# A change to a kernel

A Trainium2 kernel in Tile. Each change is traced through the code before it is run; then its result is given, and at the end why.

## The inputs

From the reference program:

~~~python
D_MODEL = 1024
BATCH = 1
SEQ = 256
DEPTH = 2
HEAD_DIM = 64
EPS = 1e-6
S5_WIDTH = 256
S5_GROUP = 16
S5_GROUPS = S5_WIDTH // S5_GROUP
S5_STATE = 64
CONV_WIDTH = D_MODEL - S5_WIDTH
CONV_HEADS = CONV_WIDTH // HEAD_DIM
CONV_K = 3
IN_EVEN = S5_WIDTH + 3 * CONV_WIDTH
MOBA_HEADS = 4
NSA_HEADS = 12
NSA_KV_HEADS = 2
NSA_GROUP = NSA_HEADS // NSA_KV_HEADS
MOBA_W = MOBA_HEADS * HEAD_DIM
NSA_W = NSA_HEADS * HEAD_DIM
KV_W = NSA_KV_HEADS * HEAD_DIM
IN_ODD = 3 * MOBA_W + NSA_W + 6 * KV_W + 3 * NSA_HEADS
MOBA_BLOCK = 256
MOBA_TOPK = 3
CMP_BLOCK = 32
CMP_STRIDE = 16
CMP_HIDDEN = 256
SEL_BLOCK = 64
SEL_TOPK = 8
WINDOW = 512
Q_BLOCK = 64
FORCED_SCORE = 1e4
N_GROUPS = 4
EXPERTS_PER_GROUP = 4
N_EXPERTS = N_GROUPS * EXPERTS_PER_GROUP
EXPERT_TOPK = 2
EXPERT_FF = 256
kernel_name = 'hybrid_s5_conv_moba_nsa_hmoe'
~~~

The reference program's inputs, by name, type and shape:

~~~text
x: float32 [1, 256, 1024]
ev_norm_mix: float32 [1, 1024]
ev_w_in: float32 [1, 1024, 2560]
ev_w_out: float32 [1, 1024, 1024]
s5_lam_re: float32 [1, 16, 64]
s5_lam_im: float32 [1, 16, 64]
s5_log_dt: float32 [1, 16]
s5_b_re: float32 [1, 16, 64, 16]
s5_b_im: float32 [1, 16, 64, 16]
s5_c_re: float32 [1, 16, 16, 64]
s5_c_im: float32 [1, 16, 16, 64]
s5_d: float32 [1, 256]
s5_w_glu: float32 [1, 256, 256]
conv_w: float32 [1, 3, 768]
conv_b: float32 [1, 768]
od_norm_mix: float32 [1, 1024]
od_w_in: float32 [1, 1024, 2340]
od_w_out: float32 [1, 1024, 1024]
moba_q_norm: float32 [1, 64]
moba_k_norm: float32 [1, 64]
nsa_q_norm: float32 [1, 64]
nsa_kcmp_norm: float32 [1, 64]
nsa_ksel_norm: float32 [1, 64]
nsa_kwin_norm: float32 [1, 64]
cmp_pe_k: float32 [1, 32, 64]
cmp_w1_k: float32 [1, 2048, 256]
cmp_w2_k: float32 [1, 256, 64]
cmp_pe_v: float32 [1, 32, 64]
cmp_w1_v: float32 [1, 2048, 256]
cmp_w2_v: float32 [1, 256, 64]
moe_norm: float32 [2, 1024]
moe_w_group: float32 [2, 1024, 4]
moe_b_group: float32 [2, 4]
moe_w_expert: float32 [2, 1024, 16]
moe_b_expert: float32 [2, 16]
moe_w_gate: float32 [2, 16, 1024, 256]
moe_w_up: float32 [2, 16, 1024, 256]
moe_w_down: float32 [2, 16, 256, 1024]
~~~

## The kernel

This version passes the check below. Parts that the changes do not touch are left out, as marked.

~~~python
import math
from contextlib import ExitStack
import concourse.bass as bass
import concourse.tile as tile
from concourse import mybir
from concourse._compat import with_exitstack
F32 = mybir.dt.float32
F32R = mybir.dt.float32r
BF = mybir.dt.bfloat16
I32 = mybir.dt.int32
AF = mybir.ActivationFunctionType
OP = mybir.AluOpType
AX = mybir.AxisListType
EPS = 1e-6
RND = 12582912.0
LOG2E = 1.4426950408889634
LN2H, LN2L = 0.693359375, -2.12194440e-4
EXPC = (1 / 720, 1 / 120, 1 / 24, 1 / 6, 0.5, 1.0, 1.0)
NEG = -1e30
P = 128
_CST = {}
_SML = {}
_S5 = {}
def _table(d, items):
    o = 0
    for n, w in items:
        d[n] = (o, w)
        o += w
    return o
NCST = _table(_CST, [("tri", 128), ("iota", 64), ("cmask", 128), ("m01", 32), ("blk", 128), ("rep", 192), ("bm", 6),
                     ("least", 16), ("sel", 20)])
NSM0 = 8 * 3 + 12 + 32 + 128
NSML = _table(_SML, [("ldt", 8), ("lr", 8), ("li", 8), ("trig", 12), ("gcol", 32), ("ident", 128),
# ... lines 34 to 36 left out
EV_SPLIT = 'vvvvvvvvvvvvvvvvvvvv'
EV_STEPS = '0000000001111111111221111000'
EV_CONV = 'vvvvvv'
OD_SPLIT = 'vvvvvvvvvvvvvvppvvpppvvppppppppppppp'
OD_ORDER = 'T0 S3 C1 M3 E2 Q V-1 D'
EV_OUT_POOL = ()
OD_OUT_POOL = (1, 3, 5, 9, 11, 13)
OD_WAIT = {1: 3, 3: 3, 4: 2, 5: 3, 6: 1, 7: 3}
FIX = 6
OD_SLABS = [(0, 512), (512, 292), (804, 512), (1316, 512), (1828, 512)]
@with_exitstack
def tile_trunk(ctx: ExitStack, tc: tile.TileContext, x, cst, sml, s5c, ev_w_in, ev_w_out, od_w_in, od_w_out,
# ... lines 49 to 51 left out
    cpool = ctx.enter_context(tc.tile_pool(name="consts", bufs=1))
    ring = ctx.enter_context(tc.tile_pool(name="ring", bufs=10))
    big = ctx.enter_context(tc.tile_pool(name="big", bufs=1))
    psum = ctx.enter_context(tc.tile_pool(name="psum", bufs=2, space=bass.MemoryType.PSUM))
    def ps(tag, shape, dt=F32):
        return psum.tile(shape, dt, name=tag, tag=tag, bufs={"acc": 3, "mm": 2, "tp": 2, "o": 1}[tag])
    ctx.enter_context(tc.manual_schedule())
    h = big.tile([P, 2, 1024], F32, name="h")
    S = cpool.tile([P, NSML], F32, name="sml")
    C = cpool.tile([P, NCST], F32, name="cst")
    sy.dma_start(S[:, :NSM0], sml[:, :NSM0])
    def load_x(f):
        v = slice(f * 512, (f + 1) * 512)
        sy.dma_start(h[:, :, v], x[:, v].rearrange("(t p) n -> p t n", p=P))
    load_x(0)
    def cs(n):
        o, w = _CST[n]
        return C[:, o:o + w]
    def sm(n):
        o, w = _SML[n]
        return S[:, o:o + w]
    ident = sm("ident")
    zero = cpool.tile([P, P], BF, name="zero")
    ve.memset(zero, 0.0)
    spare = cpool.tile([P, 1], F32, name="spare")
    ve.memset(spare, 1.0)
    gcol = sm("gcol").rearrange("p (i c) -> p i c", i=4)
    def slab():
        return ring.tile([P, 2048], F32, name="slab")
    def load_ev(i, parts=1):
        out = []
        for k in range(2):
            s = slab().rearrange("p (i n) -> p i n", i=2)
            n = 2 // parts
            for m in range(parts):
                o = 4 * i + 2 * k + m * n
                sy.dma_start(s[:, m * n:(m + 1) * n], ev_w_in[o:o + n].rearrange("i p n -> p i n"))
                if o == 0:
                    load_x(1)
            out += [s[:, m].rearrange("p (c n) -> p c n", c=8) for m in range(2)]
        return out
    def load_od(i):
        off, n = OD_SLABS[i]
        out = []
        for k in range(2):
            s = slab()[:, :4 * n]
            sy.dma_start(s, bass.AP(tensor=od_w_in.tensor, offset=od_w_in.offset + off * 1024 + k * 4 * n,
                                    ap=[[8 * n, P], [1, 4 * n]]))
            out.append(s.rearrange("p (c n) -> p c n", c=4))
        return out
    def load_out(src):
        out = []
        for k in range(4):
            s = slab().rearrange("p (c n) -> p c n", c=2)
            sy.dma_start(s, src[k * 2 * P:(k + 1) * 2 * P, :].rearrange("(c p) n -> p c n", p=P))
            out += [s[:, 0], s[:, 1]]
        return out
    def expert(w, l, e):
        return w[l, e] if isinstance(e, int) else w[l, bass.ds(e, 1)].rearrange("o a b -> (o a) b")
    def load_expert(l, e, s=None):
        return [load_half(l, e, m, slab() if s is None else s[m]) for m in range(2)]
    def load_half(l, e, m, s):
        v = s.rearrange("p (k c n) -> p k c n", k=2, c=4)
        for k, w in enumerate((w_gate, w_up)):
            sy.dma_start(v[:, k], expert(w, l, e).rearrange("(p c) f -> p c f", c=8)[:, 4 * m:4 * m + 4])
        return v
    def load_down(l, es):
        out = []
        for e in es:
            s = slab().rearrange("p (c n) -> p c n", c=2)
            sy.dma_start(s, expert(w_down, l, e).rearrange("(p c) d -> p c d", c=2))
            out.append(s)
        return out
    MAGIC = float(0x5F3759DF)
    half = [slice(0, 64), slice(64, 128)]
    def rsq2(pool, y, v, shape, eng=None):
        e = eng or ve
        t = [pool.tile(list(shape), F32, name=f"rsq{i}_{len(shape)}_{shape[-1]}", bufs=2) for i in range(2)]
        e.tensor_scalar(y.bitcast(I32), v.bitcast(I32), -0.5, MAGIC, op0=OP.mult, op1=OP.add)
        e.tensor_scalar(t[0], v, -0.5, None, op0=OP.mult)
        for _ in range(3):
            e.tensor_tensor(t[1], y, y, op=OP.mult)
            e.tensor_tensor(t[1], t[1], t[0], op=OP.mult)
            if eng:
                e.tensor_scalar(t[1], t[1], 1.5, None, op0=OP.add)
                e.tensor_tensor(y, t[1], y, op=OP.mult)
            else:
                e.scalar_tensor_tensor(y, t[1], 1.5, y, op0=OP.add, op1=OP.mult)
    def sumsq(ss, t):
        junk = big.tile([P, 1024], BF, name="junk")
        ac.activation(junk, h[:, t], AF.Square, accum_out=ss[:, t:t + 1])
    def rstd(ss, eng=None):
        rs = big.tile([P, 2], F32, name="rs", bufs=2)
        (eng or ve).tensor_scalar(ss, ss, 1.0 / 1024, EPS, op0=OP.mult, op1=OP.add)
        rsq2(big, rs, ss, (P, 2), eng)
        return rs
    def root_rstd(ss, rs):
        e = [big.tile([P, 2], F32, name=f"rt{i}", bufs=2) for i in range(2)]
        ve.scalar_tensor_tensor(ss[:, 0], ss[:, 1], 1.0 / 1024, ss[:, 0], op0=OP.mult, op1=OP.add)
        ac.activation(e[0], ss[:, 0], AF.Sqrt)
        yield
        ve.reciprocal(rs, e[0])
        ve.tensor_tensor(e[1], rs, rs, op=OP.mult)
        ve.scalar_tensor_tensor(e[1], e[1], -0.5, ss[:, 0], op0=OP.mult, op1=OP.mult)
        ve.scalar_tensor_tensor(rs, e[1], 1.5, rs, op0=OP.add, op1=OP.mult)
    def new_ss():
        return big.tile([P, 2], F32, name="ss", bufs=2)
    def split(hi, lo, src, eng=None):
        ac.activation(hi, src, AF.Copy)
        (eng or ve).tensor_tensor(lo, src, hi.bitcast(F32), op=OP.subtract)
    def copy(i, o, s):
        if i % 2:
            ac.activation(o, s, AF.Copy)
        else:
            ve.tensor_copy(o, s)
    def col(v, c):
        return v[:, c * P:(c + 1) * P]
    def h_T(i):
        xh = big.tile([P, 8, 256], F32R, name="xh")
        xl = big.tile([P, 8, 256], F32R, name="xl")
# ... lines 172 to 188 left out
    def warm(n):
        p = ps("tp", [P, 512])
        for _ in range(n):
            pe.matmul(p.rearrange("p (a n) -> p a n", a=4), zero, zero[:, None, :].to_broadcast([P, 4, P]), start=True,
                      stop=True)
    def late_consts():
        nonlocal identb, trib, cmaskb, onesb, wr
        identb = cpool.tile([P, P], BF, name="identb")
        po.tensor_copy(identb, ident)
        trib = cpool.tile([P, P], BF, name="trib")
        po.tensor_copy(trib, cs("tri"))
        cmaskb = cpool.tile([P, P], BF, name="cmaskb")
        po.tensor_copy(cmaskb, cs("cmask"))
        onesb = cpool.tile([P, P], BF, name="onesb")
# ... lines 203 to 209 left out
    def even():
        with tc.tile_pool(name="even", bufs=1, reuse_waits="tile") as sp:
            order = [("u", 0), ("u", 1)] + [(k, j) for j in range(6) for k in ("xc", "gc", "gb")]
            W, slabs = {}, {}
            def weights(i):
                if i < 20:
                    wh = sp.tile([P, 8, P], F32R, name="w", bufs=6)
                    wl = sp.tile([P, 8, P], F32R, name="w", bufs=6)
                    W[i] = [wh, wl]
                    if i:
                        parts(i, 0, 8)
            def parts(i, a, b):
                wh, wl = W[i][:2]
                split(wh[:, a:b], wl[:, a:b], slabs[i // 4][i % 4][:, a:b], po if EV_SPLIT[i] == 'p' else ve)
# ... lines 224 to 238 left out
            def mm(i, c0, c1):
                if c0 == 0:
                    W[i].append(ps("mm" if i > 1 else "acc", [P, 256]))
                wh, wl, p = W[i]
                for n, (a, b) in enumerate(((wh, xh), (wh, xl), (wl, xh))):
                    for c in range(c0, c1):
                        pe.matmul(p, a[:, c], b[:, c], start=(c == 0 and n == 0), stop=(c == 7 and n == 2))
                return p
# ... lines 247 to 260 left out
            rB = sp.tile([P, 2, 256], F32, name="rB")
            yh = big.tile([P, 8, 256], F32R, name="yh")
            yl = big.tile([P, 8, 256], F32R, name="yl")
            uT = sp.tile([P, 2, 256], F32, name="uT")
            z = sp.tile([P, 258], F32, name="z")
# ... lines 266 to 271 left out
            for i, (k, j) in enumerate(order):
# ... lines 273 to 288 left out
                elif k == "xc":
                    st["xc"] = sp.tile([P, 256], F32, name="xc")
                    tt(st["xc"], p, rB[:, 1], op=OP.mult)
                elif k == "gc":
                    tt(z[:, 2:], p, st["xc"], op=OP.mult)
                    cv = sp.tile([P, 256], F32, name="cv")
# ... lines 295 to 300 left out
                else:
                    y = sp.tile([P, 256], F32, name="yb", tag="xc")
                    tt(y, p, st["cv"], op=OP.mult)
                    split(yh[:, 2 + j], yl[:, 2 + j], y)
                if i == 17:
                    dense = Dense(lambda: sp.tile([P, 1024], F32R, name="w", bufs=6), 1024,
# ... lines 307 to 315 left out
    class Dense:
        def __init__(s, alloc, n, units, yh, yl, pool):
            s.alloc, s.n, s.units, s.yh, s.yl, s.pool, s.W, s.done = alloc, n, units, yh, yl, pool, {}, 0
        def weights(s, k):
            while s.done < min(k, len(s.units)):
                _, v, o = s.units[s.done]
                wh, wl = s.alloc(), s.alloc()
                ac.activation(wh, v[:, o:o + s.n], AF.Copy)
                (po if s.done in s.pool else ve).tensor_tensor(wl, v[:, o:o + s.n], wh.bitcast(F32), op=OP.subtract)
                s.W[s.done] = wh, wl
                s.done += 1
        def mm(s, i, t, acc, first, last, fs=None):
            c = s.units[i][0]
            wh, wl = s.W[i]
            for m, (a, b) in enumerate(((s.yh, wh), (s.yl, wh), (s.yh, wl))):
                for f in fs or range(s.n // 512):
                    pe.matmul(acc[t, f], a[:, c, t * P:(t + 1) * P], b[:, f * 512:(f + 1) * 512],
                              start=(first and m == 0), stop=(last and m == 2))
# ... lines 334 to 350 left out
        def add(s, t, f, acc):
            o = s.units[-1][2] if s.n == 512 else f * 512
            v = h[:, t, o:o + 512]
            ve.tensor_tensor(v, v, acc[t, f], op=OP.add)
            if not t or o < 512:
                half_sum(t, o // 512)
            if not t and o:
                x_in["xh"] = big.tile([P, 2, 8, P], F32R, name="xhm", tag="xh")
                first_part(0)
    class S5:
        def __init__(s, sp):
            s.sp = sp
        def first(s):
            sp = s.sp
            s.T = T = lambda n, shape=(P, 8), dt=F32: sp.tile(list(shape), dt, name=n)
# ... lines 366 to 412 left out
        def load(s):
            s.cw = s.sp.tile([P, NS5], F32, name="s5c")
            sy.dma_start(s.cw, s5c)
            s.glu = s.cw[:, _S5["glu"][0]:][:, :_S5["glu"][1]]
        def prep(s):
            T = s.T
# ... lines 419 to 426 left out
            W = T("s5W", (P, 4, 8))
# ... lines 428 to 473 left out
            def cmul(o, a, b):
                tt(y1, a, b2(b[:, 0]), op=OP.mult)
                tt(y2, a, b2(b[:, 1]), op=OP.mult)
                tt(o[:, 0], y1[:, 0], y2[:, 1], op=OP.subtract)
                tt(o[:, 1], y1[:, 1], y2[:, 0], op=OP.add)
# ... lines 479 to 487 left out
            w12 = s.sp.tile([P, 2, 4, 8, 16], F32, name="s5w", tag="s5X")
# ... lines 489 to 501 left out
            E = T("s5E", (P, 2, 8, 64))
# ... lines 503 to 531 left out
            s.Oc = Oc = s.sp.tile([P, 4, 2, 8, 16], F32, name="s5Oc", tag="s5Bc")
# ... lines 533 to 536 left out
        def shuffle(s, uT):
            sp = s.sp
            s.uT = uT
            uS = sp.tile([P, 2, 4, 64], F32, name="uS")
            ve.tensor_copy(uS, uT.rearrange("p i (c s) -> p i s c", s=4))
            s.u4 = u4 = sp.tile([P, 9, 64], F32, name="u4")
            ve.memset(u4[:, 8], 0.0)
            for k in range(4):
                for m in range(4):
                    sy.dma_start(u4[32 * k:32 * k + 32, m:8:4], uS[32 * m:32 * m + 32, :, 3 - k])
        def spread(s, v, i):
            Z = s.Z[i % 2]
            for q in range(2):
                sl, o = slice(64 * q, 64 * q + 64), slice(16 * q, 16 * q + 16)
                copy(1, Z[sl, :, :, o].rearrange("p r a h -> p (r a) h"), v[sl].rearrange("p r a h -> p (r a) h"))
            return Z
        def steps(s, yh, yl):
# ... lines 554 to 556 left out
            def rows(r):
                for q in range(2):
                    sl, o = slice(64 * q, 64 * q + 64), slice(16 * q, 16 * q + 16)
                    copy(q, s.Bk[sl, :, :, o], s.Bc[sl, :, r].rearrange("p k a h -> p a k h"))
# ... lines 561 to 581 left out
            D = sp.tile([P, 2, 8, 64], F32, name="s5D", tag="s5Bk")
            t12 = sp.tile([P, 2, 2, 8, 64], F32, name="s5t", tag="s5ET")
# ... lines 584 to 587 left out
            Z = [s.spread(s.Bc[:, l], l) for l in range(2)]
            yield
            pk = [ps("tp", [P, 4, P]) for _ in range(2)]
            def lag(l):
                for i in range(2):
                    f = lambda v: v[:, 4 * i:4 * i + 4].rearrange("p a h -> p (a h)")
                    pe.matmul(pk[i][:, l], f(Z[l][:, 0]), f(Cb[:, 0]), start=True, stop=False)
                    pe.matmul(pk[i][:, l], f(Z[l][:, 1]), f(Cb[:, 1]), start=False, stop=True)
# ... lines 596 to 619 left out
            X = T("s5X", (P, 2, 8, 65))
# ... lines 621 to 628 left out
            Z = [s.spread(s.Oc[:, t], t) for t in range(2)]
# ... lines 630 to 632 left out
            def out(t):
                for i in range(2):
                    for r in range(2):
                        for m in range(4):
                            sl = slice(32 * m, 32 * m + 32)
                            pe.matmul(p[i][sl, t], Z[t][:, r, 4 * i + m], X[:, r, 4 * i + m, 0:64],
                                      start=False, stop=True, skip_group_check=True, tile_position=(0, 32 * m))
# ... lines 640 to 647 left out
            for t in (2, 3):
                out(t)
            yT = sp.tile([P, 2, 256], F32, name="s5yT", tag="uS")
            for i in range(2):
                ac.activation(yT[:, i].rearrange("p (c t) -> p t c", t=4), p[i], AF.Gelu_apprx_tanh)
            yield
            glu = s.glu.rearrange("p (k m) -> p k m", k=2)
            for m in range(2):
                p = ps("tp", [P, 256])
                for k in range(2):
                    pe.matmul(p, glu[:, k, m * P:(m + 1) * P], yT[:, k], start=(k == 0), stop=(k == 1))
                sg = sp.tile([P, 256], F32, name="s5g", tag=f"s5Z{m}")
                ac.activation(sg, p, AF.Sigmoid)
                tt(sg, sg, yT[:, m], op=OP.mult)
                split(yh[:, m], yl[:, m], sg)
            yield
    def odd():
        with tc.tile_pool(name="odd", bufs=1, reuse_waits="tile") as sp:
            T = lambda n, shape, dt=F32, bufs=1, tag=None: sp.tile(list(shape), dt, name=n, bufs=bufs, tag=tag or n)
            tt, ts, tr, stt = ve.tensor_tensor, ve.tensor_scalar, ve.tensor_reduce, ve.scalar_tensor_tensor
            gk_m, gkc, gks, gkw = [sm("gain")[:, i:i + 1] for i in (1, 3, 4, 5)]
            slabs = {0: load_od(0), 2: load_od(2)}
            w1 = []
            for src in (cw1k, cw1v):
                w1.append([])
                for k in range(2):
                    s = slab().rearrange("p (j n) -> p j n", j=8)
                    sy.dma_start(s, src[k * 1024:(k + 1) * 1024, :].rearrange("(j p) n -> p j n", p=P))
                    w1[-1].append(s)
            slabs[1] = load_od(1)
            jobs = []
            def work():
                for j in list(jobs):
                    if next(j, jobs) is jobs:
                        jobs.remove(j)
            pieces = [(0, 0, 256), (0, 256, 256), (1, 0, 292), (2, 0, 256), (2, 256, 256), (3, 0, 256), (3, 256, 256),
                      (4, 0, 256), (4, 256, 256)]
            order = (0, 1, 3, 2, 4, 5, 7, 6, 8)
            W, acc, after = {}, {}, {}
            wtile = lambda: T("w", (P, 584), F32R, 7)
            nq = 0
            def prep(q):
                if q < 36:
                    s, o, n = pieces[order[q // 4]]
                    if s not in slabs:
                        slabs[s] = load_od(s)
                    v = slabs[s][q % 4 // 2][:, 2 * (q % 2):2 * (q % 2) + 2, o:o + n]
                    w = [wtile()[:, :2 * n].rearrange("p (c n) -> p c n", c=2) for _ in range(2)]
                    split(w[0], w[1], v, po if OD_SPLIT[q] == 'p' else ve)
                    W[q] = w
            def quantum():
                nonlocal nq
                if nq < 36:
                    q, nq = nq, nq + 1
                    i, c0 = order[q // 4], 2 * (q % 4)
                    prep(q + 2)
                    n = pieces[i][2]
                    if c0 == 0:
                        if n > 256:
                            acc[i] = [ps("acc", [P, 512])[:, :n] for _ in range(2)]
                        else:
                            p = ps("mm", [P, 2, 256])
                            acc[i] = [p[:, t] for t in range(2)]
                    wh, wl = W.pop(q)
                    for m, (a, b) in enumerate(((xh, wh), (xh, wl), (xl, wh))):
                        for k in range(2):
                            for t in range(2):
                                pe.matmul(acc[i][t], a[:, c0 + k, t * P:(t + 1) * P], b[:, k],
                                          start=(c0 + k == 0 and m == 0 and (n > 256 or t == 0)),
                                          stop=(c0 + k == 7 and m == 2), skip_group_check=True)
                    if c0 == 6:
                        jobs.append(after[i])
                work()
            def quanta(n):
                for _ in range(n):
                    quantum()
            fl = big.tile([P, 2, 16, 64], F32, name="fl", tag="yh")
            po.memset(fl, 0.0)
            ss = new_ss()
            prep(0)
            xh, xl, more = h_T(1)
            for c in more:
                if c:
                    quantum()
                else:
                    prep(1)
                if c < 4:
                    sumsq(ss, c // 2)
            rs = rstd(ss, po)
            heads = lambda v: v.rearrange("p (h d) -> p h d", h=4)
            def head_rms(i):
                sq = T("sq", (P, 2, 4, 64), tag="hn", bufs=3)
                s, r = T("hss", (P, 2, 4), bufs=2), T("hrs", (P, 2, 4), bufs=2)
                for t in range(2):
                    ac.activation(sq[:, t], heads(acc[i][t]), AF.Square, scale=rs[:, t:t + 1])
                tr(s[:, :, :, None], sq, axis=AX.X, op=OP.add)
                po.tensor_scalar(s, s, 1.0 / 64, EPS, op0=OP.mult, op1=OP.add)
                rsq2(sp, r, s, (P, 2, 4), po)
                po.tensor_tensor(r, r, rs[:, :, None].to_broadcast([P, 2, 4]), op=OP.mult)
                return r
            kS = [T(f"kS{m}", (P, 2, 2, 256), F32R) for m in range(2)]
            kmS = [T(f"kmS{m}", (P, 4, 256), F32R) for m in range(2)]
            def keys(i):
                r = head_rms(i)
                for _ in range(OD_WAIT[i]):
                    yield
                N = []
                for k in range(2):
                    n = T("hn", (P, 2, 2, 2, 64), bufs=3)
                    for t in range(2):
                        tt(n[:, t], heads(acc[i][t])[:, 2 * k:2 * k + 2, None, :].to_broadcast([P, 2, 2, 64]),
                           r[:, t, 2 * k:2 * k + 2, None, None].to_broadcast([P, 2, 2, 64]), op=OP.mult)
                    N.append(n)
                    yield
                for k in range(2):
                    p = ps("tp", [P, 2, 2, P])
                    for hd in range(2):
                        for t in range(2):
                            pe.transpose(p[:, hd, t], N[k][:, t, hd].rearrange("p c d -> p (c d)"), ident)
                    v = p.rearrange("p h t n -> p h (t n)")
                    if i == 1:
                        (o, lo), g = [s[:, :, k] for s in kS], (gks, gkw)[k]
                    else:
                        (o, lo), g = [s[:, 2 * k:2 * k + 2] for s in kmS], gk_m
                    ac.activation(o, v, AF.Copy, scale=g)
                    stt(lo, v, g, o.bitcast(F32), op0=OP.mult, op1=OP.subtract)
                    yield
            g8 = T("g8", (P, 3))
            ts(g8, sm("gain")[:, 0:3], 0.125, None, op0=OP.mult)
            qS = {}
            def queries(i):
                r = head_rms(i)
                for _ in range(OD_WAIT[i]):
                    yield
                n = T("hn", (P, 2, 4, 64), bufs=3)
                for t in range(2):
                    tt(n[:, t], heads(acc[i][t]), r[:, t, :, None].to_broadcast([P, 4, 64]), op=OP.mult)
                yield
                g = g8[:, 0:1] if i == 6 else g8[:, 2:3]
                q = T("qS", (P, 2, 2, 256), F32R, 3)
                p = ps("tp", [P, 2, 2, P])
                for j in range(2):
                    for t in range(2):
                        pe.transpose(p[:, j, t], n[:, t, 2 * j:2 * j + 2].rearrange("p h d -> p (h d)"), ident)
                v = p.rearrange("p j t n -> p j (t n)")
                for k in range(2):
                    ac.activation(q[half[k], k], v[half[k]], AF.Copy, scale=g[half[k]])
                for k in range(2):
                    stt(q[half[1 - k], k], v[half[k]], g[half[k]], q[half[k], k].bitcast(F32), op0=OP.mult,
                        op1=OP.subtract)
                qS[i] = q
                if 3 < i < 6:
                    yield
                    yield from batch(i)
            vsw, vm = T("vsw", (P, 2, 2, 128)), T("vm", (P, 2, 256))
            gates = T("gates", (P, 2, 3, 2, 6))
            def plain_values(i):
                o = vm if i == 8 else vsw.rearrange("p t b n -> p t (b n)")
                for t in range(2):
                    ac.activation(o[:, t], acc[i][t][:, 0:256], AF.Copy, scale=rs[:, t:t + 1])
                if i == 2:
                    for t in range(2):
                        ac.activation(gates[:, t].rearrange("p b k g -> p (b k g)"), acc[2][t][:, 256:292], AF.Sigmoid,
                                      scale=rs[:, t:t + 1])
                yield
            E = big.tile([P, 2048], F32, name="early", tag="yl")
            kd = E[:, 0:1024].rearrange("p (t h a d) -> p t h a d", t=2, h=4, a=2)
            w2c = E[:, 1024:1280].rearrange("p (c i n) -> p c i n", c=2, i=2)
            hid, hT = E[:, 1280:1536], E[:, 1536:1792].rearrange("p (c n) -> p c n", c=2)
            kc, kn = E[:, 1792:1920], E[0:64, 1920:2048].rearrange("p (c n) -> p c n", c=2)
            pev = sm("pe").rearrange("p (i j) -> p i j", i=2)
            w2 = sm("w2").rearrange("p (i c n) -> p i c n", i=2, c=2)
            po.tensor_copy(w2c, w2.rearrange("p i c n -> p c i n"))
            kcS, vpad = T("kcS", (P, 224), F32R), T("vpad", (96, 2, 6, 64))
            po.memset(kcS.bitcast(F32), 0.0)
            def blocks(i):
                for t in range(2):
                    ac.activation(kd[:, t], heads(acc[i][t])[:, :, None, :].to_broadcast([P, 4, 2, 64]), AF.Copy,
                                  scale=rs[:, t:t + 1])
                yield
                for i in range(2):
                    p = ps("tp", [P, 2, 2, P])
                    for hd in range(2):
                        for t in range(2):
                            pe.transpose(p[:, hd, t], kd[:, t, 2 * i + hd].rearrange("p a d -> p (a d)"), ident)
                    for r in range(2):
                        v = p[half[r]]
                        iv = bass.AP(tensor=v.tensor, offset=v.offset + r, ap=[v.ap[0], [2, 16], [256, 2], [16, 15]])
                        o = fl[half[r], i].rearrange("p s (h n) -> p s h n", h=2)[:, :, :, 0:15]
                        tt(o, iv, pev[half[r], i, :, None, None].to_broadcast([64, 16, 2, 15]), op=OP.add)
                    yield
            def compressed(ph):
                ac.activation(hid, ph, AF.Gelu_apprx_tanh)
                yield
                p = ps("tp", [P, 2, P])
                for c in range(2):
                    pe.transpose(p[:, c], hid[:, c * P:(c + 1) * P], ident)
                ve.tensor_copy(hT, p)
                yield
                p = ps("tp", [P, P])
                for c in range(2):
                    pe.matmul(p, hT[:, c], w2c[:, c].rearrange("p i n -> p (i n)"), start=(c == 0), stop=(c == 1))
                ac.activation(kc, p, AF.Copy)
                css, crs, sq = T("css", (P, 1)), T("crs", (P, 1)), T("csq", (P, 64), tag="hn", bufs=3)
                ac.activation(sq, p[:, 0:64], AF.Square, accum_out=css)
                po.tensor_scalar(css, css, 1.0 / 64, EPS, op0=OP.mult, op1=OP.add)
                rsq2(sp, crs, css, (P, 1), po)
                for _ in range(2):
                    yield
                ts(kn, kc[0:64, None, 0:64].to_broadcast([64, 2, 64]), crs[0:64], None, op0=OP.mult)
                yield
                p = ps("tp", [P, 512])
                pe.transpose(p[:, 0:64], kn.rearrange("p c d -> p (c d)"), ident[0:64, 0:64])
                rep = cs("rep").rearrange("p (h m) -> p h m", h=2)
                for hd in range(2):
                    pe.matmul(p[0:96, 128 + 128 * hd:256 + 128 * hd], rep[:, hd], kc, start=True, stop=True,
                              skip_group_check=True)
                v = p[:, 0:64].rearrange("p (h n) -> p h n", h=2)[:, :, 0:16]
                o = kcS[:, 0:64].rearrange("p (h m n) -> p h m n", h=2, m=2)
                ac.activation(o[:, :, 0], v, AF.Copy, scale=gkc)
                stt(o[:, :, 1], v, gkc, o[:, :, 0].bitcast(F32), op0=OP.mult, op1=OP.subtract)
                for hd in range(2):
                    tt(vpad[:, hd], p[0:96, None, 192 + 128 * hd:256 + 128 * hd].to_broadcast([96, 6, 64]),
                       cs("bm")[0:96, :, None].to_broadcast([96, 6, 64]), op=OP.mult)
                yield
                yield from batch(3)
            m01 = cs("m01").rearrange("p (t n) -> p t n", t=2)
            madd = T("madd", (P, 2, 16))
            ts(madd, m01, 1e30, NEG, op0=OP.mult, op1=OP.add)
            pcT = {}
            def batch(i):
                g0 = 2 * (i - 3)
                sc = T("sc", (P, 2, 2, 6, 16))
                po.memset(sc, 0.0)
                s = T("sb", (P, 2, 2, 2, 16))
                bcg = lambda m: m[:, :, None, :].to_broadcast([P, 2, 2, 16])
                for k in range(2):
                    p = ps("acc", [P, 512])
                    for t in range(2):
                        for g in range(2):
                            o = 32 * (2 * t + g)
                            pe.matmul(p[:, o:o + 192], qS[i][:, k, g, t * P:(t + 1) * P], kcS[:, 32 * k:32 * k + 192],
                                      start=True, stop=True, skip_group_check=True)
                    v = p[:, 0:128].rearrange("p (t g m n) -> p t g m n", t=2, g=2, m=2)
                    tt(s[:, k], v[:, :, :, 0], bcg(madd), op=OP.add)
                    tt(s[:, k], v[:, :, :, 1], s[:, k], op=OP.add)
                yield
                sf = s.rearrange("p k t g n -> p (k t g) n")
                cm = T("cm", (P, 8))
                tr(cm[:, :, None], sf, axis=AX.X, op=OP.max)
                tt(sf, sf, cm[:, :, None].to_broadcast([P, 8, 16]), op=OP.subtract)
                yield
                ac.activation(s, s, AF.Exp)
                yield
                for k in range(2):
                    tt(s[:, k], s[:, k], bcg(m01), op=OP.mult)
                tr(cm[:, :, None], sf, axis=AX.X, op=OP.add)
                ts(cm, cm, 1e-30, None, op0=OP.max)
                ve.reciprocal(cm, cm)
                yield
                c4 = cm.rearrange("p (k t g) -> p k t g", k=2, t=2)
                tt(c4, c4, gates[:, :, 0, :, g0:g0 + 2].rearrange("p t k g -> p k t g"), op=OP.mult)
                for k in range(2):
                    tt(sc[:, k, :, g0:g0 + 2], s[:, k], c4[:, k, :, :, None].to_broadcast([P, 2, 2, 16]), op=OP.mult)
                yield
                p = ps("tp", [P, 2, 2, P])
                for k in range(2):
                    for t in range(2):
                        pe.transpose(p[0:96, k, t], sc[:, k, t].rearrange("p g n -> p (g n)"), ident)
                v = T("pcT", (96, 2, 2 * P), bufs=2)
                ac.activation(v, p[0:96].rearrange("p k t n -> p k (t n)"), AF.Copy)
                pcT[g0] = pcT[g0 + 1] = v
            units = [(g, t, k) for g in range(6) for t, k in ((0, None), (1, 0), (1, 1))]
            units += [(g, t, None) for g in (6, 7) for t in range(2)]
            nu = len(units)
            U = [{} for _ in units]
            ready = set()
            O = {}
            def shape(u):
                g, t, k = units[u]
                if g > 5:
                    return [(0, 0), (1, 0)], 256, (t + 1) * P
                if t == 0:
                    return [(0, 0), (0, 1), (1, 0), (1, 1)], P, P
                return [(k, 0), (k, 1)], 256, 256
            def scores(u):
                g, t, hk = units[u]
                parts, w, nk = shape(u)
                i, j = (3 + g // 2, g % 2) if g < 6 else (6, g - 6)
                p = U[u]["s"] = ps("acc", [P, 512])
                for n, k in enumerate((0, 1) if hk is None else (hk,)):
                    for m in range(2):
                        if g < 6:
                            o, r = p[:, 256 * n:][:, :2 * w].rearrange("p (b n) -> p b n", b=2), kS[m][:, k, :, 0:w]
                        else:
                            o, r = p[:, 256 * n:256 * n + 256], kmS[m][:, 2 * j + k]
                        pe.matmul(o, qS[i][:, k, j, t * P:(t + 1) * P], r, start=(m == 0 and n == 0), stop=False,
                                  skip_group_check=True)
                v = p.rearrange("p (q n) -> p q n", n=w)[:, :, nk - P:nk]
                pe.matmul(v, identb, cmaskb[:, None, :].to_broadcast([P, len(parts), P]), start=False, stop=True,
                          skip_group_check=True)
            def maxima(u):
                parts, w, nk = shape(u)
                mx = U[u]["m"] = T("mx", (P, 4), bufs=3)[:, :len(parts)]
                tr(mx[:, :, None], U[u]["s"].rearrange("p (q n) -> p q n", n=w)[:, :, :nk], axis=AX.X, op=OP.max,
                   negate=True)
            def exps(u):
                parts, w, nk = shape(u)
                su, pr = T("su", (P, 4), bufs=3)[:, :len(parts)], T("pr", (P, 512), bufs=3)
                for q in range(len(parts)):
                    ac.activation(pr[:, q * nk:(q + 1) * nk], U[u]["s"][:, q * w:q * w + nk], AF.Exp,
                                  bias=U[u]["m"][:, q:q + 1], accum_out=su[:, q:q + 1])
                U[u].update(su=su, pr=pr)
            def scaled(u):
                g, t, hk = units[u]
                parts, w, nk = shape(u)
                su, pr, n = U[u]["su"], U[u]["pr"], len(parts)
                ve.reciprocal(su, su)
                if g < 6:
                    k = slice(0, 2) if hk is None else slice(hk, hk + 1)
                    v = su.rearrange("p (k b) -> p k b", b=2)
                    tt(v, v, gates[:, t, 1:3, k, g].rearrange("p b k -> p k b"), op=OP.mult)
                if n == 4:
                    v = pr.rearrange("p (q n) -> p q n", q=4)
                    tt(v, v, su[:, :, None].to_broadcast([P, 4, P]), op=OP.mult)
                else:
                    for q in range(n):
                        v = pr[:, q * nk:(q + 1) * nk]
                        ts(v, v, su[:, q:q + 1], None, op0=OP.mult)
            def turned(u):
                parts, w, nk = shape(u)
                n = len(parts) * nk
                p, pT = ps("tp", [P, 512]), T("pT", (P, 512), bufs=3)
                for c in range(n // P):
                    pe.transpose(p[:, c * P:(c + 1) * P], U[u]["pr"][:, c * P:(c + 1) * P], ident)
                ac.activation(pT[:, :n], p[:, :n], AF.Copy)
                U[u]["pT"] = pT
            def values(u):
                g, t, hk = units[u]
                if hk == 0:
                    return
                us = [u] if hk is None else [u - 1, u]
                parts, w, nk = shape(u)
                if t == 0:
                    O[g] = ps("o", [P, 256])
                o = O[g]
                ops = []
                for v in us:
                    for q, (k, b) in enumerate(shape(v)[0]):
                        for c in range(t + 1):
                            ops.append((b, c, k, U[v]["pT"][:, q * nk + c * P:q * nk + (c + 1) * P]))
                first, n = [t == 0] * 2, len(ops)
                for b, c, k, r in sorted(ops, key=lambda x: x[:3]):
                    v = vsw[:, c, b, 64 * k:64 * k + 64] if g < 6 else vm[:, c, (2 * (g - 6) + k) * 64:][:, :64]
                    pe.matmul(o[half[k], t * P:(t + 1) * P], v, r, start=first[k], stop=(g > 5), skip_group_check=True,
                              tile_position=(0, 64 * k))
                    first[k] = False
                if t == 1:
                    if g < 6:
                        for k in range(2):
                            pe.matmul(o[half[k]], vpad[:, k, g], pcT[g][:, k], start=False, stop=True,
                                      skip_group_check=True, tile_position=(0, 64 * k))
                    c = (2 + g) % 8
                    split(yh[:, c], yl[:, c], o)
                    ready.add(g)
            after.update({0: blocks(0), 1: keys(1), 7: keys(7), 2: plain_values(2), 8: plain_values(8)})
            after.update({i: queries(i) for i in (3, 4, 5, 6)})
            quanta(9)
            ph = ps("o", [P, 256])
            for j in range(16):
                for i in range(2):
                    pe.matmul(ph[half[i]], fl[:, i, j], w1[i][j // 8][:, j % 8], start=(j == 0), stop=(j == 15),
                              tile_position=(0, 64 * i))
                if j % 4 == 3:
                    work()
            jobs.append(compressed(ph))
            quanta(4)
            yh = big.tile([P, 8, 256], F32R, name="yh")
            yl = big.tile([P, 8, 256], F32R, name="yl")
            dense, nd = None, 0
            for i in range(-3, nu + 1):
                for c in OD_ORDER.split():
                    if c == 'Q':
                        quanta(3 if i == -3 else 1)
                    elif c == 'D':
                        if dense and nd < 8 and nd in ready:
                            dense.weights(nd + 3)
                            for t in range(2):
                                dense.mm(nd, t, low, nd == 0, nd == 7)
                            nd += 1
                    else:
                        j = i + int(c[1:])
                        if 0 <= j < nu:
                            dict(S=scores, C=scaled, M=maxima, E=exps, T=turned, V=values)[c[0]](j)
                if nq == 36 and not dense and not jobs:
                    wo = load_out(od_w_out)
                    dense = Dense(lambda: wtile()[:, :512], 512,
                                  [((2 + i) % 8, wo[i], o) for o in (0, 512) for i in range(8)], yh, yl,
                                  OD_OUT_POOL)
                    dense.weights(2)
                    low = {(t, 0): ps("mm", [P, 512]) for t in range(2)}
            while nd < 8:
                dense.weights(nd + 3)
                for t in range(2):
                    dense.mm(nd, t, low, nd == 0, nd == 7)
                nd += 1
            for t in range(2):
                v = h[:, t, 0:512]
                tt(v, v, low[t, 0], op=OP.add)
                half_sum(t, 0)
            high = {(t, 0): ps("acc", [P, 512]) for t in range(2)}
            dense.run(8, 16, high, 3, {}, 3, 1, router_in)
    x_in = {}
    def turn_h(t, c0, n, tag, eng):
        q = ps(tag, [P, 4, P])[:, :n]
        for c in range(n):
            pe.transpose(q[:, c], col(h[:, t], c0 + c), ident)
        copy(eng, x_in["xT"][:, c0:c0 + n, t * P:(t + 1) * P], q)
    def half_sum(t, f):
        if t + f == 0:
            x_in["ss"] = big.tile([P, 2, 2], F32, name="ssm")
        junk = big.tile([P, 1024], BF, name="junk")
        ac.activation(junk[:, :512], h[:, t, f * 512:(f + 1) * 512], AF.Square, accum_out=x_in["ss"][:, f, t:t + 1])
    def first_part(t):
        ac.activation(x_in["xh"][:, t], h[:, t].rearrange("k (c p) -> k c p", c=8), AF.Copy)
    def router_in():
        x_in["xT"] = big.tile([P, 8, 256], F32, name="xT", tag="xl")
        turn_h(0, 0, 4, "mm", 0)
    def moe(l, out_of):
        with tc.tile_pool(name=f"moe{l}", bufs=1, reuse_waits="tile") as sp:
            T = lambda n, shape, dt=F32, bufs=1: sp.tile(list(shape), dt, name=n, bufs=bufs)
            tt, ts, tr, stt = ve.tensor_tensor, ve.tensor_scalar, ve.tensor_reduce, ve.scalar_tensor_tensor
            gcl = gcol[:, 2 + l]
            Gs = T("Gs", (P, 2, 192), F32R)
            po.memset(Gs.bitcast(F32), 0.0)
            L = T("L", (P, 2, 20))
            rb = sm("rb").rearrange("p (l n) -> p l n", l=2)[:, l]
            pT = T("pT", (P, 2, P))
            xl = big.tile([P, 2, 8, P], F32R, name="xlm", tag="yh")
            def lo(t, e):
                v = h[:, t].rearrange("k (c p) -> k c p", c=8)
                e.tensor_tensor(xl[:, t], v, xh[:, t].bitcast(F32), op=OP.subtract)
            def logits(t):
                part = ps("acc", [P, P])
                for c in range(8):
                    o, g = 20 * (8 * l + c), 32 * (c % 4)
                    pe.matmul(part[g:g + 32], wr[:, o:o + 32], xT[:, c, t * P:(t + 1) * P], start=(c < 4), stop=(c > 3),
                              tile_position=(0, g))
                copy(t, pT[:, t], part)
            ss, xT, xh = x_in["ss"], x_in["xT"], x_in["xh"]
            lo(0, po)
            turn_h(0, 4, 4, "mm", 1)
            half_sum(1, 1)
            turn_h(1, 0, 4, "tp", 0)
            turn_h(1, 4, 2, "tp", 0)
            turn_h(1, 6, 2, "acc", 1)
            first_part(1)
            ve.tensor_scalar(ss[:, 0], ss[:, 0], 1.0 / 1024, EPS, op0=OP.mult, op1=OP.add)
            rs = big.tile([P, 2], F32, name="rs", bufs=2)
            root = root_rstd(ss, rs)
            next(root)
            logits(0)
            for _ in root:
                pass
            logits(1)
            for t in range(2):
                p = ps("tp", [P, 20])
                pe.matmul(p, pT[:, t], cs("sel"), start=True, stop=True)
                ve.scalar_tensor_tensor(L[:, t], p, rs[:, t:t + 1], rb, op0=OP.mult, op1=OP.add)
            gl = L[:, :, 0:4]
            el = L[:, :, 4:20].rearrange("p t (g e) -> p t g e", g=4)
            v5 = L.rearrange("p t (s i) -> p (t s) i", i=4)
            vi = v5[:, :, :, None].to_broadcast([P, 10, 4, 4])
            vj = v5[:, :, None, :].to_broadcast([P, 10, 4, 4])
            beat = T("beat", (P, 10, 4, 4))
            tt(beat, vj, vi, op=OP.subtract)
            tt(beat, beat, cs("least").rearrange("p (i j) -> p i j", i=4)[:, None].to_broadcast([P, 10, 4, 4]), op=OP.is_ge)
            rank = T("rank", (P, 2, 5, 4))
            tr(rank.rearrange("p t s i -> p (t s) i")[:, :, :, None], beat, axis=AX.X, op=OP.add)
            og = T("og", (P, 2, 4))
            ts(og, rank[:, :, 0], 0.5, None, op0=OP.is_lt)
            re = rank[:, :, 1:5]
            ogb = og[:, :, :, None].to_broadcast([P, 2, 4, 4])
            M = T("M", (P, 2, 4, 4), BF)
            for t in range(2):
                stt(M[:, t], re[:, t], 1.5, ogb[:, t], op0=OP.is_lt, op1=OP.mult)
            Mf = M.rearrange("p t g e -> p t (g e)")
            warm(7)
            pc = ps("mm", [P, 3, 16])
            pe.matmul(pc[:, 0], trib, Mf[:, 0], start=True, stop=True)
            pe.matmul(pc[:, 1], onesb, Mf[:, 0], start=True, stop=False)
            pe.matmul(pc[:, 1], trib, Mf[:, 1], start=False, stop=True)
            for t in range(2):
                pe.matmul(pc[:, 2], onesb, Mf[:, t], start=(t == 0), stop=(t == 1))
            sl = T("sl", (P, 2, 16))
            ve.scalar_tensor_tensor(sl, pc[:, 0:2], 1.0, Mf, op0=OP.add, op1=OP.mult)
            Pm = T("Pm", (P, 2, 896), F32R)
            nd = 16 - FIX
            sd, ids, Q = T("sd", (P, 2, nd)), T("ids", (P, nd), I32), T("Q", (P, nd, nd))
            slx, nmax = T("slx", (P, 2, 16)), T("nmax", (P, 1), I32)
            def places(a, b):
                n, w = b - a, 64 if a < 12 else 32
                o = 64 * a if a < 12 else 768 + 32 * (a - 12)
                for t in range(2):
                    v = sl[:, t, a:b] if a < FIX else sd[:, t, a - FIX:b - FIX]
                    tt(Pm[:, t, o:o + n * w].rearrange("p (e s) -> p e s", e=n), v[:, :, None].to_broadcast([P, n, w]),
                       cs("iota")[:, None, 0:w].to_broadcast([P, n, w]), op=OP.is_equal)
            def turned(o, v):
                x = T("turned", (P, 2, nd, nd))
                tt(x, Q[:, None].to_broadcast([P, 2, nd, nd]), v[:, :, None, :].to_broadcast([P, 2, nd, nd]), op=OP.mult)
                tr(o[:, :, :, None], x, axis=AX.X, op=OP.add)
            def arrange():
                n, key, r, b = T("n", (P, 16)), T("key", (P, nd)), T("r", (P, nd)), T("b", (P, nd))
                io = lambda i: cs("iota")[:, i:i + nd]
                ve.tensor_copy(n, pc[:, 2])
                stt(key, n[:, FIX:], 16.0, io(0), op0=OP.mult, op1=OP.add)
                x = T("order", (P, nd, nd))
                tt(x, key[:, :, None].to_broadcast([P, nd, nd]), key[:, None, :].to_broadcast([P, nd, nd]), op=OP.is_gt)
                tr(r[:, :, None], x, axis=AX.X, op=OP.add)
                ts(b, r, 3.5, 32.0, op0=OP.is_lt, op1=OP.mult)
                stt(r, b, 10.0 / 32, r, op0=OP.mult, op1=OP.add)
                tt(Q, io(3)[:, :, None].to_broadcast([P, nd, nd]), r[:, None, :].to_broadcast([P, nd, nd]), op=OP.is_equal)
                tt(x, Q, io(FIX - 1)[:, None, :].to_broadcast([P, nd, nd]), op=OP.mult)
                tr(key[:, :, None], x, axis=AX.X, op=OP.add)
                ve.tensor_copy(ids, key)
                turned(sd, sl[:, :, FIX:])
                tt(n[:, FIX:], n[:, FIX:], b, op=OP.add)
                tr(nmax, n, axis=AX.X, op=OP.max)
                ve.tensor_copy(slx, sl)
                tt(slx[:, :, FIX:], slx[:, :, FIX:], b[:, None, :].to_broadcast([P, 2, nd]), op=OP.add)
            places(0, 4)
            lo(1, ve)
            O, Gf = T("O", (P, 2, 2, 4, 4)), T("G", (P, 2, 16))
            def gate_values():
                gm, ge = T("gm", (P, 2, 1)), T("ge", (P, 2, 4))
                tr(gm, gl, axis=AX.X, op=OP.max)
                tt(ge, gl, gm.to_broadcast([P, 2, 4]), op=OP.subtract)
                for t in range(2):
                    stt(O[:, 0, t], re[:, t], 0.5, ogb[:, t], op0=OP.is_lt, op1=OP.mult)
                tt(O[:, 1], M, O[:, 0], op=OP.subtract)
                Of = O.rearrange("p k t g e -> p k t (g e)")
                ov, m = T("ov", (P, 2, 2, 16)), T("m", (P, 2, 2))
                tt(ov, Of, L[:, None, :, 4:20].to_broadcast([P, 2, 2, 16]), op=OP.mult)
                tr(m[:, :, :, None], ov, axis=AX.X, op=OP.add)
                w = T("w", (P, 4, 2))
                tt(w[:, 0], m[:, 1], m[:, 0], op=OP.subtract)
                ac.activation(ge, ge, AF.Exp)
                ac.activation(w[:, 0], w[:, 0], AF.Exp)
                tr(w[:, 1, :, None], ge, axis=AX.X, op=OP.add)
                ts(w[:, 2], w[:, 0], 1.0, None, op0=OP.add)
                tt(w[:, 1], w[:, 1], w[:, 2], op=OP.mult)
                ve.reciprocal(w[:, 2], w[:, 1])
                tt(w[:, 3], w[:, 2], w[:, 0], op=OP.mult)
                tt(ov, Of, w[:, 2:4, :, None].to_broadcast([P, 2, 2, 16]), op=OP.mult)
                tt(Gf, ov[:, 0], ov[:, 1], op=OP.add)
                Gp = T("Gp", (P, 2, 16))
                ve.tensor_copy(Gp[:, :, 0:FIX], Gf[:, :, 0:FIX])
# ... lines 1205 to 1210 left out
            PT = T("PT", (P, 7, 2, P), F32R)
# ... lines 1212 to 1247 left out
            def ptrans(g):
                p = ps("tp", [P, 2, 2, P])
                n = 2 if g < 3 else 1
                for jj in range(n):
                    for t in range(2):
                        pe.transpose(p[:, jj, t], pair(t, 2 * g + jj).bitcast(F32), ident)
                ac.activation(PT[:, 2 * g:2 * g + n], p[:, :n], AF.Copy)
            wgu, wd, pgu, ys = {}, {}, {}, {}
            who = {}
            def of(j):
                if j not in who:
                    a, b = (2 * j, 2 * j + 2) if j < 6 else (12, 16)
                    who[j] = [i if i < FIX else nc.values_load(ids[0:1, i - FIX:i - FIX + 1], min_val=FIX, max_val=15,
                                                               engines=(mybir.EngineType.SP,)) for i in range(a, b)]
                return who[j]
# ... lines 1263 to 1276 left out
            def downs(j):
                wd[j] = load_down(l, of(j))
            def up(j, c0=0, c1=8):
                if c0 == 0:
                    pgu[j] = ps("mm", [P, 2, 256])
                p = pgu[j]
                n = len(wgu[j])
                w = P // n
                for c in range(c0, c1):
                    for k in range(n):
                        o = P * (j % 2) + w * k
                        pe.matmul(p[w * k:w * k + w], xgs[j // 2][:, c, o:o + w], wgu[j][k][c // 4][:, :, c % 4],
                                  start=(c == 0), stop=(c == 7), tile_position=(0, w * k))
            def act(j):
                p = pgu.pop(j)
                si = T("si", (P, 256), bufs=2)
                ac.activation(si, p[:, 0], AF.Silu, scale=rsl[:, j:j + 1])
                a = T("act", (P, 2, P), bufs=2)
                ve.scalar_tensor_tensor(a, p[:, 1].rearrange("k (p c) -> k c p", c=2), gs[:, j:j + 1],
                                        si.rearrange("k (p c) -> k c p", c=2), op0=OP.mult, op1=OP.mult)
                return a
            def turn(j, a):
                pt = ps("tp", [P, 2, P])
                for c in range(2):
                    pe.transpose(pt[:, c], a[:, c], ident)
                aT = T("aT", (P, 2, P), bufs=2)
                ve.tensor_copy(aT, pt)
                return aT
            def down(j, f):
                if f == 0:
                    ys[j] = [big.tile([P, 2, 512], F32R, name=n + "p", tag=n) for n in ("xl", "yl")]
                py = ps("acc" if f else "o", [P, 512])
                n = len(wd[j])
                w = P // n
                for c in range(2):
                    for k in range(n):
                        v = slice(w * k, w * k + w)
                        pe.matmul(py[v], aT[:, c, v], wd[j][k][:, c, f * 512:(f + 1) * 512],
                                  start=(c == 0), stop=(c == 1), tile_position=(0, w * k))
                split(ys[j][0][:, f], ys[j][1][:, f], py)
            def scatter(j, f, q=None, first=True, last=True):
                yh, yl = ys[j]
                q = q or [ps("acc", [P, 512]) for t in range(2)]
                for n, v in enumerate((yh, yl)):
                    for t in range(2):
                        pe.matmul(q[t], PT[:, j, t], v[:, f], start=(first and n == 0), stop=(last and n == 1))
                for t in range(2 * last):
                    v = h[:, t, f * 512:(f + 1) * 512]
                    tt(v, v, q[t], op=OP.add)
                    if out_of and j == 6:
                        sy.dma_start(out[t * P:(t + 1) * P, f * 512:(f + 1) * 512], v)
                return q
# ... lines 1329 to 1379 left out
    def overflow(sp, l, xT, sl, Gf, rs, xfree):
        T = lambda n, shape, dt=F32, bufs=1: sp.tile(list(shape), dt, name=n, bufs=bufs)
# ... lines 1382 to 1387 left out
        with tc.For_i(0, 16, 1) as e:
            fw = [big.tile([P, 2048], F32, name="fw0", tag="yl"), xfree.rearrange("p c n -> p (c n)")]
# ... lines 1390 to 1410 left out
            fd = big.tile([P, 2048], F32, name="fd", tag="yl")
# ... lines 1412 to 1424 left out
def _layout(i):
# ... lines 1426 to 1430 left out
    def hid(v):
        return v.reshape(*v.shape[:-1], P, 8).swapaxes(-1, -2).reshape(v.shape)
    def put(a, table, name, v):
        o, w = table[name]
        a[:, o:o + w] = np.asarray(v, z).reshape(P, w)
# ... lines 1436 to 1460 left out
    put(sml, _SML, "gain", np.stack([np.tile(f[n_][0], 2) for n_ in (
# ... lines 1462 to 1489 left out
def kernel(**inputs):
# ... lines 1491 to 1495 left out
    for name, a in _layout(inputs).items():
        a = np.ascontiguousarray(a)
        arrays[f"in_{name}_dram"] = a
        args.append(nc.dram_tensor(f"in_{name}_dram", a.shape, mybir.dt.from_np(a.dtype), kind="ExternalInput").ap())
    args.append(nc.dram_tensor("out_0_dram", (256, 1024), F32, kind="ExternalOutput").ap())
# ... lines 1501 to 1505 left out
~~~

## The check

Each version is built for the chip and then run in the instruction-level simulator with its race detector on. The run must end, and the outputs must be finite and agree with the reference within bounds. A version can fail by a data race, a semaphore race, a deadlock, NaN or inf, wrong values, a read of memory that it has not written, or a refusal by the build. The simulator fills memory that was never written with NaN and refuses most reads of bytes that still belong to an earlier tile. Tile gives a tile its slot at its first write; tiles of one tag take their slots in the order in which the code first writes them, while other ready work may be reordered; a deadlock over slots is found when the kernel is built.

## Change 1, to the kernel above

~~~diff
--- before.py
+++ after.py
@@ -825,6 +825,7 @@
                     ac.activation(kd[:, t], heads(acc[i][t])[:, :, None, :].to_broadcast([P, 4, 2, 64]), AF.Copy,
                                   scale=rs[:, t:t + 1])
                 yield
+                yield
                 for i in range(2):
                     p = ps("tp", [P, 2, 2, P])
                     for hd in range(2):
@@ -839,6 +840,7 @@
             def compressed(ph):
                 ac.activation(hid, ph, AF.Gelu_apprx_tanh)
                 yield
+                yield
                 p = ps("tp", [P, 2, P])
                 for c in range(2):
                     pe.transpose(p[:, c], hid[:, c * P:(c + 1) * P], ident)
@@ -852,7 +854,7 @@
                 ac.activation(sq, p[:, 0:64], AF.Square, accum_out=css)
                 po.tensor_scalar(css, css, 1.0 / 64, EPS, op0=OP.mult, op1=OP.add)
                 rsq2(sp, crs, css, (P, 1), po)
-                for _ in range(2):
+                for _ in range(3):
                     yield
                 ts(kn, kc[0:64, None, 0:64].to_broadcast([64, 2, 64]), crs[0:64], None, op0=OP.mult)
                 yield
@@ -1021,7 +1023,7 @@
                 if j % 4 == 3:
                     work()
             jobs.append(compressed(ph))
-            quanta(4)
+            quanta(5)
             yh = big.tile([P, 8, 256], F32R, name="yh")
             yl = big.tile([P, 8, 256], F32R, name="yl")
             dense, nd = None, 0
~~~

### Trace

1. The hunks.
- `blocks`: one more `yield` before the transposes; delays the writes of `fl` (tag "yh") and two "tp" tiles.
- `compressed`: one more `yield` after the Gelu into `hid` (in `E`, tag "yl").
- `compressed`: `range(2)` becomes `range(3)`; delays `kn`, `kcS`, `vpad` and the tail `batch(3)`.
- `quanta(4)` becomes `quanta(5)`; each main-loop trip sees one more quantum issued until all 36 are issued.
No shape, tag, operand or instruction is added; only the traced order changes.

2. How many quanta precede `ph`? `h_T` is partly left out and the items of `more` are not guessed. The passing code bounds the count N: the `ph` matmuls read `w1` and `fl`, and `compressed` needs later pieces. Each quantum ends in `work()`, which advances each job once. With `order = (0, 1, 3, 2, 4, 5, 7, 6, 8)`, jobs start at q=3 (blocks), 7 (keys 1), 11 (queries 3), 15 (plain_values 2), 19 (queries 4), 23 (queries 5), 27 (keys 7), 31 (queries 6), 35 (values 8). If `more` gives c=0..7, then N = 7+9 = 16, with q0..q15 issued.

3. Is `fl` written before `ph` reads it? `blocks` now runs: q3 `kd`, q4 idle, q5 i=0, q6 i=1. `quanta(9)` alone issues nine quanta, so q6 precedes the `ph` loop for any `more`. `acc[0]` is still read at q3, so its "mm" slot frees as before. Each "tp" tile is read in the step that writes it. Closed by `quanta(9)`.

4. `compressed`, counting works W1.. after its append. Before: W1 Gelu, W2 `hT`, W3 `kc`, W4 idle, W5 `kn`, W6 `kcS`/`vpad`, W7 batch(3) matmuls, W12 `pcT[0]`, `pcT[1]`. After: W1 Gelu, W2 idle, W3 `hT`, W4 `kc`, W5-W6 idle, W7 `kn`, W8 `kcS`/`vpad`, W9 matmuls, W14 `pcT`. Two works later, with one more supplied.

5. Tag reuse of "yl". `yl = big.tile(...)` shares the slot of `E`, but takes it at first write, the `split(yh[:, c], yl[:, c], o)` in `values(2)`. 'V-1' puts that at i=3. The last read of `E` is W8, at i=-3 (W6-W8). It precedes the split, so no slot cycle forms.

6. Does `pcT[0]` exist at `values(2)`? After: i=-3 gives W6-W8, i=-2 W9, i=-1 W10, i=0 W11, i=1 W12, i=2 W13, i=3 W14. In `OD_ORDER` 'Q' comes before 'V-1', so W14 sets `pcT[0]` just ahead of its read. Before, W12 fell at i=2, so one spare trip existed and is now used. It holds exactly.

7. Does batch(4) collide with batch(3) or precede `kcS`? Work Wk is quantum N+k-1. With N=16, queries(4) starts at q19=W4; `OD_WAIT[4]`=2: W4 rms, W5 idle, W6 `n`, W7 `qS[4]`, W8 batch(4) matmuls. The list order is `compressed` first, appended earlier, so in W8 `kcS` is written by `ac.activation(o[:, :, 0], v, ...)` before batch(4) reads it. That read is valid, with no margin.

8. But batch(4) now starts at W8 and batch(3) at W9; before, batch(3) led at W7 and batch(4) followed at W8. So overlap by one step existed with `sc`, `sb`, `cm` at bufs=1, which would itself form a slot cycle: the second `tt(s[:, k]...)` waits for a release that needs later VectorE work, in manual order. Since that version passes, N=16 is wrong or the overlap is absent. Batches span six works, so batch(4) starts at about W12-13: 19+4-N+1 ≥ 12 gives N ≤ 12. N=12 also satisfies queries(3) at q11, with four extra `work()` calls giving `qS[3]`. `gates` arrive at q15=W4. Step 7 is corrected: N is near 12, batch(4) at W12, or N=11 with q11 at W1 and batch(4) at W13. `scores(0)` at i=-3 precedes 'Q' and needs `qS[3]` by W4; queries(3) needs five works, so N=11 fails (W1..W5). N=12.

9. With N=12, before: batch(3) W7-W12, batch(4) from W12, after batch(3)'s last step in list order. The fit is exact. After: batch(3) W9-W14, batch(4) still at W12. At W12 batch(4) runs `po.memset(sc, 0.0)` and `tt(s[:, k], ...)` on new one-slot tiles. Batch(3)'s `s` is still read at W13 by `tt(sc[:, k, ...], s[:, k], ...)` on VectorE, behind the waiting instruction. The Trainium skill, PSUM page, states VectorE's queue is strict FIFO, and `tc.manual_schedule()` is in force. A cycle follows if the traced order is kept.

10. Weighing. Steps 3, 5 and 6 close. N is inferred from the passing code, not printed. The one-slot `sb` overlap is the fault expected first, found at build as a deadlock over slots.

Verdict before the run: it deadlocks (chance of passing: 15 in 100).

### Result

The version deadlocked.

~~~text
DeadlockException: Deadlock detected!
Tile slab_4641 (needed by I-4642, InstDMACopy from kernel.py::116) is waiting for a slot of tag 'slab' (without tag= or offset=, a tile's tag is its name) of pool 'ring' (bufs=10); all of that tag's slots are held by slab_3172, slab_3174, slab_3345, slab_3347, slab_4166, slab_4168, slab_4170, slab_4172, slab_4635, slab_4638.
Tile sc_3420 (needed by I-3421, InstMemset from kernel.py::883) is waiting for a slot of tag 'sc' (without tag= or offset=, a tile's tag is its name) of pool 'odd' (bufs=1); all of that tag's slots are held by sc_3270.
Tile sb_3422 (needed by I-3428, InstTensorTensor from kernel.py::894) is waiting for a slot of tag 'sb' (without tag= or offset=, a tile's tag is its name) of pool 'odd' (bufs=1); all of that tag's slots are held by sb_3272.
If the tiles on a line above must be live at the same time, raise bufs= for their tag or give some of them another tag.
  line 1503, in kernel: with tile.TileContext(nc) as tc:
~~~

## Trying a fix

Step 9 found this: `sc_3420` and `sb_3422` are batch(4)'s, waiting on batch(3)'s `sc_3270` and `sb_3272`; `slab_4641` of `load_half` stalls behind. Batch(3) moved two works and batch(4) did not. Batch(4) and then batch(5) need two more works, which cost no SBUF.

~~~diff
--- before.py
+++ after.py
@@ -798,5 +798,6 @@
                 qS[i] = q
                 if 3 < i < 6:
-                    yield
+                    for _ in range(3):
+                        yield
                     yield from batch(i)
             vsw, vm = T("vsw", (P, 2, 2, 128)), T("vm", (P, 2, 256))
~~~

Batches run at W9-W14, W14-W19 and W19-W24, each starting after the earlier one's last step in list order. `pcT[2]` at W19 is i=8, before its read at i=9; `pcT[4]` at W24 is i=13, before i=15. The third `pcT` tile comes after the first one's last read at i=6. `qS` is written when it was. The risk is N=12, inferred rather than printed, and batch steps now sharing other trips with the PSUM tiles of `scores`. Chance of passing: 86 in 100.

The patched version passed the check.

The pass confirms that batch(3), batch(4) and batch(5) no longer block one another; the patched version was not run on a chip. It does not prove N=12. The patch cures the fault and keeps every hunk, but gives up earlier starts of batch(4) and batch(5). "need two more works" overstates the need: by the count, one leaves only `sc` overlapping, whose `po.memset(sc, 0.0)` can wait for the W14 transposes.

## Why change 1 failed

The deciding rule comes from the message: tiles of one tag that are live together need as many slots. `sc`, `sb` and `cm` have one each, shared by the three calls of `batch`.

In the passing kernel `s` was last read at W11, one work before batch(4) wrote its own. `compressed` also stands before queries(4) in `jobs`, so its steps come first within a work. The first fact protected `sb` and `cm`; the second put batch(4)'s `po.memset(sc, 0.0)` behind the transposes that last read the old `sc`.

On a chip. The build stops while the instructions are being ordered, so no program exists and nothing reaches a chip.

The trace in hindsight. Steps 8 and 9 decided it, inferring N=12 since `h_T` is partly left out; step 2's 16 was a guess, withdrawn in step 8, and step 7's W8 for batch(4) and its "no margin" fall with it.

Step 8 excludes N=11 rightly: `OD_WAIT[3]` is 3, so `qS[3]` comes at the fifth work, and `scores(0)` ('S3', i=-3) follows `quanta(4)`. Its bound N ≤ 12 does not follow from the six-work span, since with N=13 batch(4) would start at W11, behind batch(3)'s last read of `s` in list order. What gives the bound is `jobs.append(after[i])`: `after` is still empty during `for c in more`, so q3 cannot run there, and at most three quanta precede `quanta(9)`. With N=11 and less excluded, this gives N=12.

Step 9's "The fit is exact" is too tight: one work was spare for `s`. The two works added by the change exceed it.

The failing run confirms step 9's cycle: `tc.manual_schedule()` keeps the traced order on each engine, so reordering could not dissolve it. The patched version shows no second fault.

To carry over. When yields are added to interleaved generators that share tags with few slots, count per work call where each call first writes and last reads each tag. Under `tc.manual_schedule()` and with no slot free, a new tile's first write traced ahead of the old tile's last read on the same engine, or ahead, on that engine, of something that this read depends on, is the cycle to look for.
